# A change to a kernel

A Trainium2 kernel in raw Bass. Each change is traced through the code before it is run; then its result is given, and at the end why.

## The inputs

From the reference program:

~~~python
D_MODEL = 1024
BATCH = 1
SEQ = 1024
DEPTH = 1
DEC_BATCH = 8
DEC_SEQ = 1
PAST_LEN = 2048
PAGE_SIZE = 128
NSA_HEADS = 8
NSA_KV_HEADS = 2
NSA_HPG = NSA_HEADS // NSA_KV_HEADS
HEAD_DIM = 64
CMP_LEN = 32
CMP_STRIDE = 16
CMP_RATIO = CMP_LEN // CMP_STRIDE
CMP_HIDDEN = 256
SEL_BLOCK = 64
SEL_TOPK = 16
WINDOW = 512
Q_BLOCK = 128
SEL_BIG = 1e9
HG_HEADS = 4
HG_DK = 128
HG_DV = 128
HG_CHUNK = 64
REL_BUCKETS = 32
REL_MAX_DIST = 4096
D_FF = ((8 * D_MODEL // 3 + 127) // 128) * 128
CONV_W = 3
DN_ALPHA = (2.0 * DEPTH) ** 0.25
DN_BETA = (8.0 * DEPTH) ** -0.25
LN_EPS = 1e-5
NSA_QW = NSA_HEADS * HEAD_DIM
NSA_KVW = NSA_KV_HEADS * HEAD_DIM
HG_KW = HG_HEADS * HG_DK
HG_VW = HG_HEADS * HG_DV
IN_SIZES = (NSA_QW,) + (NSA_KVW,) * 6 + (3 * NSA_HEADS, HG_KW, HG_KW, HG_VW, HG_VW, 2 * D_MODEL)
D_IN = sum(IN_SIZES)
kernel_name = "nsa_hgrn2_parallel_deepnorm_adaln_step"
~~~

The reference program's inputs, by name, type and shape:

~~~text
x_prompt: float32 [1, 1024, 1024]
x_sample: float32 [8, 1, 1024]
cache_cmp_k: float32 [1, 160, 128, 2, 64]
cache_cmp_v: float32 [1, 160, 128, 2, 64]
cache_sel_k: float32 [1, 160, 128, 2, 64]
cache_sel_v: float32 [1, 160, 128, 2, 64]
cache_win_k: float32 [1, 8, 512, 2, 64]
cache_win_v: float32 [1, 8, 512, 2, 64]
state_hgrn: float32 [1, 8, 4, 128, 128]
state_ffn_conv: float32 [1, 8, 2, 2816]
page_table: int32 [8, 16]
c_prompt: float32 [1, 1024]
c_sample: float32 [8, 1024]
rel_table: float32 [32, 8]
hg_lower_bounds: float32 [2, 512]
w_ada: float32 [1, 1024, 6144]
b_ada: float32 [1, 6144]
w_in: float32 [1, 1024, 5400]
cmp_w1: float32 [1, 2, 2048, 256]
cmp_b1: float32 [1, 2, 256]
cmp_w2: float32 [1, 2, 256, 64]
cmp_b2: float32 [1, 2, 64]
cmp_pe: float32 [1, 2, 32, 64]
w_nsa_o: float32 [1, 512, 1024]
hg_norm_w: float32 [1, 128]
w_hg_o: float32 [1, 512, 1024]
w_out: float32 [1, 1024, 1024]
ln1_g: float32 [1, 1024]
ln1_b: float32 [1, 1024]
w_up: float32 [1, 1024, 2816]
w_gate: float32 [1, 1024, 2816]
conv_w: float32 [1, 3, 2816]
conv_b: float32 [1, 2816]
w_down: float32 [1, 2816, 1024]
ln2_g: float32 [1, 1024]
ln2_b: float32 [1, 1024]
~~~

## The kernel

This version passes the check below. Parts that the changes do not touch are left out, as marked.

~~~python
from contextlib import ExitStack
import math
import numpy as np
import concourse.bass as bass
from concourse import mybir
ALU = mybir.AluOpType
ACT = mybir.ActivationFunctionType
AX = mybir.AxisListType
F32 = mybir.dt.float32
F32R = mybir.dt.float32r
I32 = mybir.dt.int32
U32 = mybir.dt.uint32
P = 128
D = 1024
KD = D // P
L = 1024
NT = L // P
NB = 8
T = L + NB
PAST = 2048
HEADS, KV, HD = 8, 2, 64
HPG = HEADS // KV
GD = KV * HD
STRIDE, CLEN = 16, 32
# ... lines 25 to 29 left out
NCD = CH - 1
NCP = L // STRIDE - 1
BUCKETS, MAXDIST = 32, 4096
HH, DK, DV = 4, 128, 128
# ... lines 34 to 45 left out
(Z_Q, Z_KC, Z_VC, Z_KS, Z_VS, Z_KW, Z_VW, Z_GATE, Z_QH, Z_FH, Z_IH, Z_GH, Z_MERGE) = [
    sum(SIZES[:i]) for i in range(len(SIZES))]
# ... lines 48 to 57 left out
def constants():
# ... lines 59 to 66 left out
    ends = np.arange(NCD) * STRIDE + CLEN - 1
# ... lines 68 to 71 left out
    row = np.arange(NB * HEADS)
# ... lines 73 to 87 left out
def build(nc, a, o):
# ... lines 89 to 91 left out
    def sem(name):
        if name in stores:
            return stores[name]
        held.append(nc.alloc_semaphore(name))
        return held[-1]
# ... lines 97 to 100 left out
    def sb(where, name, shape, dt=F32, side=None):
        return where.enter_context(nc.sbuf_tensor(name, shape, dt, side=side))
    with ExitStack() as ctx:
        PS = ctx.enter_context(nc.psum_tensor("PS", [P, 8, 512], F32))
        m = {}
        m["ident"] = sb(ctx, "ident", [P, P])
# ... lines 107 to 113 left out
        m["x1"] = nc.dram_tensor("x1_rows", [T, D], F32)
# ... lines 115 to 117 left out
        with ExitStack() as left:
            with ExitStack() as att:
                with ExitStack() as h:
# ... lines 121 to 124 left out
                    m["kv"] = sb(att, "kv", [P, NT + 1, 6 * GD + 3 * HEADS], side="right")
                    m["qT"] = sb(att, "qT", [P, 4, T], side="right")
                    m["ksT"] = sb(att, "ksT", [P, T], side="right")
                    m["kwT"] = sb(att, "kwT", [P, T], side="right")
                    m["bg"] = sb(att, "bg", [P, NT + 1, 3 * HEADS], side="right")
                    project_attention(nc, a, o, m, PS, sem)
                m["kcTp"] = sb(att, "kcTp", [P, P], side="right")
                m["vcp"] = sb(att, "vcp", [P, GD], side="right")
                with ExitStack() as dec:
                    m["kcT"] = sb(dec, "kcT", [P, NB, NCD], side="right")
                    m["vc"] = sb(dec, "vc", [P, NB, GD], side="right")
                    m["Qz"] = sb(dec, "Qz", [P, NB * 72], side="right")
                    m["Qd"] = sb(dec, "Qd", [P, NB * HEADS], side="right")
                    m["rows"] = sb(dec, "cache_rows", [P, NB], I32, side="right")
                    compress(nc, a, o, m, PS, sem)
                    m["oT"] = sb(left, "oT", [P, 4, T])
                    top = nc.sbuf_top - 4 * KV * (W_TOEP + W_WTOEP)
                    m["toep"] = nc.alloc_sbuf_tensor_at("toeplitz_0", [P, KV, W_TOEP + W_WTOEP], F32, offset=top)
                    m["toep_at"] = top
                    decode_attention(nc, a, o, m, PS, sem)
# ... lines 145 to 150 stand in the diff
                map0 = nc.sbuf_base
                def at(name, shape, offset, dt=F32):
                    return nc.alloc_sbuf_tensor_at(name, shape, dt, offset=map0 + offset)
                m["h_low"] = at("part_lo", [P, KD, T], 110208)
                m["h_low0"] = at("h_lo_first", [P, T], 59552)
                m["iv"] = at("iv", [P, NT + 1, HH * DV], 0)
                m["ss"] = at("ss", [P, (NT + 1) * HH], 18432)
                qkl = at("q_k_logf", [P, HH, 3, T], 63680)
                m["qh"], m["kk"], m["lf"] = (qkl[:, :, x, :] for x in range(3))
                small = nc.alloc_sbuf_tensor_at("dec_columns", [P, 4, HH * NB], F32, offset=ada_at)
                m["fd"], m["qd"], m["kd"], m["eend"] = (small[:, x, :].rearrange("p (h b) -> p h b", h=HH) for x in range(4))
                m["hl"] = [m["h_low0"][:, :]] + [m["h_low"][:, k, :] for k in range(1, KD)]
                project_hgrn(nc, a, o, m, PS, sem, at, nc.alloc_sbuf_tensor_at("scan_keep", [P, P], F32, offset=low_at))
                m["hl"] = [m["h_low"][:, k, :] for k in range(KD)]
                m["nref"] = nc.alloc_sbuf_tensor_at("minus_middle", [P, HH, NT], F32, offset=low_at + 1024)
                m["state"] = nc.alloc_sbuf_tensor_at("state", [P, 2, DV], F32, offset=low_at)
# ... lines 167 to 173 left out
            m["w_high"] = [m["w_out_hi"][:, k, :] for k in range(6)] + [m["w_out_hi2"][:, k, :] for k in range(2)]
# ... lines 175 to 177 left out
        def low(name, shape, offset, dt=F32):
            return nc.alloc_sbuf_tensor_at(name, shape, dt, offset=low0 + offset)
# ... lines 180 to 182 left out
        ff = {x: sem("fu_" + x) for x in ("mm_done", "hi_done", "lo_done")}
        ff["raw_in"] = [sem(f"fu_raw_in{i}") for i in range(3)]
# ... lines 185 to 188 left out
    def __init__(self, eng, sem, n=0):
        self.eng, self.sem, self.n = eng, sem, n
# ... lines 191 to 200 left out
def modulation_and_norm(nc, a, o, m, PS, sem):
    ident, adaT, hTh, hTl, epsc, cT, bT, gsum = (m[x] for x in ("ident", "adaT", "hTh", "hTl", "epsc", "cT", "bT", "gsum"))
    w_dram = a["w_ada"][0].rearrange("(k p) n -> p k n", p=P)
    consts_in, c_in, x_in = sem("m_consts_in"), sem("m_c_in"), [sem("m_x_in0"), sem("m_x_in1")]
    WR = 3
    w_in = [sem(f"m_w_in{i}") for i in range(WR)]
# ... lines 207 to 211 left out
    with ExitStack() as st:
        def sb(name, shape, dt=F32):
            return st.enter_context(nc.sbuf_tensor(name, shape, dt))
# ... lines 215 to 224 left out
        rows = [P] * NT + [NB]
        block = st.enter_context(nc.Block())
        @block.sync
        def _(sp):
# ... lines 229 to 237 left out
            for n, ch in enumerate(early):
                if n >= WR:
                    sp.wait_ge(ada_done, n - WR + 1)
                sp.dma_start(w[:, n % WR], w_dram[:, :, 512 * ch:512 * ch + 512]).then_inc(w_in[n % WR], 16)
        @block.tensor
        def _(pe):
# ... lines 244 to 250 left out
            def rows_of(n):
                pe.wait_ge(w_in[n % WR], 16 * (n // WR + 1))
# ... lines 253 to 287 left out
        def _(act):
# ... lines 289 to 295 left out
            def row_copy(n):
# ... lines 297 to 299 left out
                act.activation(arow[:, n % 2, :], PS[:, 6 + n % 2, :], ACT.Copy).then_inc(row_read, 1)
# ... lines 301 to 310 left out
        def _(v):
# ... lines 312 to 317 left out
            for part, mine in enumerate((range(4), range(4, NT + 1))):
# ... lines 319 to 333 left out
                for t in mine:
                    r = rows[t]
                    v.tensor_scalar(x[0:r, t, :], x[0:r, t, :], mv[0:r, t, 0:1], sd[0:r, t:t + 1],
                                    ALU.subtract, ALU.mult).then_inc(xn_ready, 1)
# ... lines 338 to 346 left out
            def high(k, c):
                v.tensor_copy(hTh[:, k, c].bitcast(F32R), hT[:, k, c]).then_inc(hi_done, 1)
# ... lines 349 to 370 left out
def r32(ap):
    return ap.bitcast(F32R)
class SplitWeights:
    def __init__(self, nc, st, sem, name, width, placed=None):
        if placed is None:
            self.raw = st.enter_context(nc.sbuf_tensor(name + "_raw", [P, 2, 4, width], F32))
            self.hi = st.enter_context(nc.sbuf_tensor(name + "_hi", [P, 2, KD, width], F32))
            self.lo = st.enter_context(nc.sbuf_tensor(name + "_lo", [P, 2, KD, width], F32))
# ... lines 379 to 381 left out
        self.raw_in = [sem(name + "_raw_in0"), sem(name + "_raw_in1")]
        self.hi_done, self.lo_done = sem(name + "_hi_done"), sem(name + "_lo_done")
    def room(self, sp, half):
        if half >= 2:
            sp.wait_ge(self.lo_done, half - 1)
    def high(self, act, u, landed, free=None, cols=256):
        if free is not None:
            act.wait_ge(*free)
        for s in range(2):
            act.wait_ge(self.raw_in[s], landed)
            act.activation(r32(self.hi[:, u % 2, 4 * s:4 * s + 4, 0:cols]), self.raw[:, s, :, 0:cols], ACT.Copy).then_inc(self.hi_done, 1)
    def low(self, pool, u, landed, cols=256):
        for s in range(2):
            pool.wait_ge(self.hi_done, 2 * u + s + 1)
            pool.wait_ge(self.raw_in[s], landed)
            k = slice(4 * s, 4 * s + 4)
            pool.tensor_tensor(r32(self.lo[:, u % 2, k, 0:cols]), self.raw[:, s, :, 0:cols], self.hi[:, u % 2, k, 0:cols],
                               ALU.subtract).then_inc(self.lo_done, 1)
    def ready(self, pe, u):
        pe.wait_ge(self.lo_done, 2 * u + 2)
def product(pe, out, left, right, tiles):
    for k in range(tiles):
        (lh, ll), (rh, rl) = left(k), right(k)
        for i, (x, y) in enumerate(((lh, rh), (lh, rl), (ll, rh))):
            last = pe.matmul(out, r32(x), r32(y), start=k + i == 0, stop=k == tiles - 1 and i == 2)
    return last
def products(pe, PS, events, weights, mm_done, even_read, odd_read, h_in=()):
    unit = -1
    for e, (u, left, right, rows, cols) in enumerate(events):
        if u != unit:
            unit = u
            weights.ready(pe, u)
        if e < len(h_in):
            pe.wait_ge(h_in[e], 32)
        if e >= 8:
            pe.wait_ge(odd_read if e % 2 else even_read, e // 2 - 3)
        product(pe, PS[0:rows, e % 8, 0:cols], left, right, KD).then_inc(mm_done, 1)
W3 = T // 3
def of_h(m, t0, cols):
    return lambda k: (m["hTh"][:, k, t0:t0 + cols], m["hl"][k][:, t0:t0 + cols])
def of_w(weights, u, c0, cols):
    return lambda k: (weights.hi[:, u % 2, k, c0:c0 + cols], weights.lo[:, u % 2, k, c0:c0 + cols])
def project_attention(nc, a, o, m, PS, sem):
    kv, qT, ksT, kwT, bg, ident = (m[x] for x in ("kv", "qT", "ksT", "kwT", "bg", "ident"))
    w_dram = a["w_in"][0].rearrange("(k p) n -> p k n", p=P)
    mm_done, spilled = sem("pa_mm_done"), sem("pa_spilled")
    even_read, odd_read, kT_done, kT_read, stored = (sem("pa_" + x) for x in ("even_read", "odd_read", "kT_done", "kT_read", "stored"))
    with ExitStack() as st:
        UW = 2 * GD + 3 * HEADS
        weights = SplitWeights(nc, st, sem, "w_att", UW)
        units = [(Z_KC, 2 * GD), (Z_KS, 2 * GD), (Z_KW, UW), (Z_Q, 2 * GD), (Z_Q + P, 2 * GD)]
        events, dst = [], []
        for u, (z0, cols) in enumerate(units[:3]):
# ... lines 435 to 442 left out
        ends = [sum(e[0] <= u for e in events) for u in range(len(units))]
        NEV = len(events)
# ... lines 445 to 447 left out
        def _(sp):
            for u, (z0, cols) in enumerate(units):
                for s in range(2):
                    weights.room(sp, 2 * u + s)
                    if z0 < Z_KC:
                        wq = weights.raw[:, s, :, 0:cols].rearrange("p k (j g c) -> p k j g c", j=2, g=KV)
                        for g in range(KV):
                            for k in range(4):
                                src = w_dram[:, 4 * s + k, z0 + 256 * g:z0 + 256 * g + P].rearrange("p (j c) -> p j c", j=2)
                                sp.dma_start(wq[:, k, :, g], src).then_inc(weights.raw_in[s], 16)
                    else:
                        sp.dma_start(weights.raw[:, s, :, 0:cols], w_dram[:, 4 * s:4 * s + 4, z0:z0 + cols]).then_inc(weights.raw_in[s], 16)
# ... lines 460 to 462 left out
            sp.wait_ge(even_read, (KVQ + 1) // 2)
            sp.wait_ge(odd_read, KVQ // 2)
# ... lines 465 to 483 left out
        def _(pe):
            products(pe, PS, events, weights, mm_done, even_read, odd_read)
            pe.wait_ge(even_read, (NEV + 1) // 2)
            pe.wait_ge(odd_read, len(events) // 2)
# ... lines 488 to 497 left out
        def read(eng, e, done):
            eng.wait_ge(mm_done, e + 1)
# ... lines 500 to 509 left out
        def _(act):
# ... lines 511 to 518 left out
            act.wait_ge(odd_read, KVQ // 2)
            act.wait_ge(even_read, (NEV + 1) // 2)
# ... lines 521 to 529 left out
        def _(v):
# ... lines 531 to 533 left out
            for n, (dstT, c0, cols) in enumerate(((ksT, 0, 512), (ksT, 512, 512), (kwT, 0, 512), (kwT, 512, 512), (ksT, L, NB), (kwT, L, NB))):
                v.wait_ge(kT_done, n + 1)
                v.tensor_copy(dstT[:, c0:c0 + cols], PS[:, n, 0:cols]).then_inc(kT_read, 1)
def compress(nc, a, o, m, PS, sem):
    ident, kcT, vc, kcTp, vcp, Qz, Qd, qT, rowsI = (m[x] for x in ("ident", "kcT", "vc", "kcTp", "vcp", "Qz", "Qd", "qT", "rows"))
# ... lines 539 to 541 left out
    loads, units = [], []
# ... lines 543 to 551 left out
    RING = 4
    w_in, small_in, pt_in = [sem("cp_w1_in0"), sem("cp_w1_in1")], sem("cp_small_in"), sem("cp_pages_in")
    raw_in = [sem(f"cp_raw_in{i}") for i in range(RING)]
# ... lines 555 to 559 left out
    with ExitStack() as st:
        def sb(name, shape, dt=F32):
            return st.enter_context(nc.sbuf_tensor(name, shape, dt))
        raw = sb("raw", [P, RING, STRIDE * GD])
# ... lines 564 to 799 left out
        def _(act):
            def gelu(u):
                which = units[u][0]
                nb, c, nc_ = shape(u)
                for hh in range(2):
# ... lines 805 to 807 left out
                    act.activation(m2[:, hh, 0:nb * c], PS[:, 3, 0:nb * c], ACT.Copy).then_inc(m2_read, 1)
                    if hh and u in late_at:
# ... lines 810 to 813 left out
                        act.activation(arow[:, :], PS[:, 7, :], ACT.Copy).then_inc(wa_read, 1)
# ... lines 815 to 827 left out
        def _(v):
# ... lines 829 to 856 left out
            def first_difference(n):
# ... lines 858 to 862 left out
                v.tensor_tensor(e[:, :, c], e[:, :, c], od[:, :, c], ALU.subtract).then_inc(d1_done, 1)
# ... lines 864 to 920 left out
def decode_attention(nc, a, o, m, PS, sem):
    ident, kv, ksT, kwT, bg, kcT, vc, Qz, Qd, rowsI, oT = (m[x] for x in (
        "ident", "kv", "ksT", "kwT", "bg", "kcT", "vc", "Qz", "Qd", "rows", "oT"))
# ... lines 924 to 939 left out
    with ExitStack() as st:
        def sb(name, shape, dt=F32):
            return st.enter_context(nc.sbuf_tensor(name, shape, dt))
# ... lines 943 to 957 left out
        S = sb("S_sel", [R, PAST + 1])
# ... lines 959 to 968 left out
        I = sb("imp_group", [R, PAST // SELB])
# ... lines 970 to 1013 left out
        def _(pe):
            def bias_piece(i):
                c0, cols = pieces[i]
                if i >= 3:
                    pe.wait_ge(bias_read, i - 2)
                pe.matmul(PS[0:R, 1 + i % 3, 0:cols], tab64, oh[:, c0:c0 + cols], start=True, stop=True).then_inc(bias_mm, 1)
# ... lines 1020 to 1057 left out
            for i, (c0, cols) in enumerate(rev_pieces):
                if i >= 2:
                    pe.wait_ge(rev_read, i - 1)
                pe.matmul(PS[0:HEADS, 1 + i % 2, 0:cols], tab[UP, :], oh_p[:, c0:c0 + cols], start=True, stop=True).then_inc(rev_mm, 1)
# ... lines 1062 to 1094 left out
        def _(act):
            act.dma_start(oh[:, 0:B_WIN], a["c_oh_dec"][:, 0:B_WIN]).then_inc(far_oh_in, 16)
            def bias_piece(i):
                c0, cols = pieces[i]
                act.wait_ge(bias_mm, i + 1)
                act.activation(bias[:, c0:c0 + cols], PS[0:R, 1 + i % 3, 0:cols], ACT.Copy).then_inc(bias_read, 1)
# ... lines 1101 to 1108 left out
            for b in range(NB):
# ... lines 1110 to 1112 left out
                act.activation(KwT[:, b % 2, :], PS[:, 1 + b % 2, :], ACT.Copy).then_inc(kwT_read, 1)
            for n, (c0, cols) in enumerate(rev_pieces):
                act.wait_ge(rev_mm, n + 1)
                act.activation(revS[:, c0:c0 + cols], PS[0:HEADS, 1 + n % 2, 0:cols], ACT.Copy).then_inc(rev_read, 1)
# ... lines 1117 to 1119 left out
        def _(v):
# ... lines 1121 to 1202 left out
            for g in range(KV):
                r = slice(HD * g, HD * g + HD)
                src = PS[r, 7, 0:2 * P].rearrange("p (b h) -> p b h", h=32)[:, :, HPG * g:HPG * g + HPG]
                v.tensor_copy(oT[r, :, L:T], src.rearrange("p b j -> p j b")).then_inc(o_done, 1)
def prompt_attention(nc, a, o, m, PS, sem):
    ident, kv, ksT, kwT, bg, kcTp, vcp, qT, oT = (m[x] for x in ("ident", "kv", "ksT", "kwT", "bg", "kcTp", "vcp", "qT", "oT"))
    assert L // SELB <= TOPK
    steps = [(j, i) for j in range(HPG) for i in range(NT)]
# ... lines 1211 to 1218 left out
    for n, (j, i) in enumerate(steps):
        for g in range(KV):
            first.append(len(groups))
            mine = tiles(i)
            groups += [(q, mine[q:q + 4]) for q in range(0, len(mine), 4)]
            if g == KV - 1:
                groups.append((0, [("k", x) for x in range(3)]))
    first.append(len(groups))
    (dve, qk_done, scored, exp_done, coef_done, spread_done, tr_done, even_read, odd_read, pv_done,
# ... lines 1228 to 1233 stand in the diff
            return st.enter_context(nc.sbuf_tensor(name, shape, dt))
        above, below = m["toep_at"] + 4 * KV * (W_TOEP + W_WTOEP), nc.sbuf_base
        TB1 = nc.alloc_sbuf_tensor_at("toeplitz_1", [P, KV, W_TOEP], F32, offset=above)
        WB1 = [nc.alloc_sbuf_tensor_at("toeplitz_win_1", [P, W_WTOEP], F32, offset=above + 4 * KV * W_TOEP), sb("toeplitz_win_1b", [P, W_WTOEP])]
        toep = m["toep"]
        TB = [[toep[:, g, 0:W_TOEP] for g in range(KV)], [TB1[:, g, :] for g in range(KV)]]
        WB = [[toep[:, g, W_TOEP:] for g in range(KV)], [WB1[g][:, :] for g in range(KV)]]
        S_, W_, C_ = 0, L, L + WIN + P
        SW = L + WIN + 2 * P
        S = sb("scores", [P, 2, KV, SW])
        PT = sb("PT", [P, 2, KV, 14 * P])
        mn = sb("mins_p", [P, 2, 3, KV])
        sm = sb("sums_p", [P, 2, 3, KV])
        cf = sb("coef_p", [P, 2, 3, KV])
        spread = sb("coef_spread", [P, 3 * KV, HD])
        cT = sb("coef_T", [P, 3, P])
        assert nc.sbuf_base <= m["toep_at"]
        block = st.enter_context(nc.Block())
        @block.sync
        def _(sp):
            for j in range(1, HPG):
                if j >= 2:
                    sp.wait_ge(scored, 4 * NT * (j - 1))
                for g in range(KV):
                    h = HPG * g + j
                    t = bass.AP(m["rev"], h * NREV, [[1, P], [1, W_TOEP]])
# ... lines 1260 to 1265 stand in the diff
            def add_branches(n):
                j, i = steps[n]
                pool.wait_ge(o_scaled, n + 1)
                pool.tensor_tensor(cT[:, 0, :], cT[:, 0, :], cT[:, 1, :], ALU.add).then_inc(pool_own, 1)
                pool.wait_ge(pool_own, n + 1)
                pool.tensor_tensor(oT[:, j, P * i:P * i + P], cT[:, 0, :], cT[:, 2, :], ALU.add).then_inc(o_added, 1)
            for n in range(NS):
                pool.wait_ge(coef_done, n + 1)
                if n:
                    pool.wait_ge(tr_done, first[KV * n])
                pool.tensor_copy(spread[:, :, :], cf[:, n % 2].rearrange("p x g -> p (x g)")[:, :, None].to_broadcast([P, 3 * KV, HD]))\
# ... lines 1277 to 1282 stand in the diff
        def _(pe):
            def query(n, g):
                j, i = steps[n]
                return qT[HD * g:HD * g + HD, j, P * i:P * i + P]
            def full_scores(n):
                i = steps[n][1]
                keys = P * (i + 1)
                last = [None, None]
                for c in range(0, keys, 512):
                    e = min(c + 512, keys)
                    for g in range(KV):
                        if n and c == 0:
                            pe.wait_ge(scored, 4 * (n - 1) + 3 + g)
# ... lines 1296 to 1298 left out
            def near_scores(n):
                i = steps[n][1]
                w0, nw = P * window(i)[0], P * len(window(i))
                for c in range(0, nw, 512):
                    e = min(c + 512, nw)
                    for g in range(KV):
                        if c == 0:
                            pe.wait_ge(scored, 4 * n + 1 + g)
# ... lines 1307 to 1309 left out
            def transposes(n, g):
# ... lines 1311 to 1313 left out
                for G in range(first[KV * n + g], first[KV * n + g + 1]):
                    if G >= 3:
                        e = G - 3
                        pe.wait_ge(odd_read if e % 2 else even_read, e // 2 + 1)
# ... lines 1318 to 1330 left out
            def values(n):
                i = steps[n][1]
                G = first[KV * (n + 1)]
                pe.wait_ge(even_read, (G + 1) // 2)
                pe.wait_ge(odd_read, G // 2)
# ... lines 1336 to 1359 left out
        def copy_groups(eng, n, g, odd, done):
            for G in range(first[KV * n + g], first[KV * n + g + 1]):
# ... lines 1362 to 1365 left out
                if mine[0][0] == "k":
# ... lines 1367 to 1369 left out
                    (eng.tensor_copy(d, s) if odd else eng.activation(d, s, ACT.Copy)).then_inc(done, 1)
# ... lines 1371 to 1374 left out
                (eng.tensor_copy(d, s) if odd else eng.activation(d, s, ACT.Copy)).then_inc(done, 1)
        @block.scalar
        def _(act):
# ... lines 1378 to 1380 left out
            def full(n, g):
                act.wait_ge(scored, 4 * n + g + 1)
# ... lines 1383 to 1385 left out
            def near(n, g):
                act.wait_ge(scored, 4 * n + g + 3)
# ... lines 1388 to 1393 left out
            for n in range(NS):
                if n + 1 < NS:
                    for g in range(KV):
                        full(n + 1, g)
                copy_groups(act, n, 0, 0, even_read)
                if n + 1 < NS:
                    near(n + 1, 0)
# ... lines 1401 to 1406 stand in the diff
            def back(tiles_, n, g, at, step, count):
                ap = tiles_[steps[n][0] % 2][g]
                return bass.AP(ap.tensor, ap.offset + at, [list(ap.ap[0]), [-step, count]])
            def score(n, g, x, src, bias, c, cols):
                return v.tensor_tensor_reduce(S[:, n % 2, g, c:c + cols], src, bias, 1.0, 0.1 * BIG, ALU.add, ALU.min, mn[:, n % 2, x, g:g + 1])
            def full(n, g):
                j, i = steps[n]
# ... lines 1414 to 1421 left out
                score(n, g, 1, PS[:, 2 * g:2 * g + 2, :].rearrange("p a b -> p (a b)")[:, 0:nk], back(TB, n, g, nk - 1, 1, nk), S_, nk)\
                    .then_inc(scored, 1)
            def near(n, g):
# ... lines 1425 to 1430 left out
                score(n, g, 0, PS[:, 2 * g + 1, P:P + nc_], back(TB, n, g, P * (i + 1) - CLEN, STRIDE, nc_), C_, nc_).then_inc(scored, 1)
# ... lines 1432 to 1441 left out
            def outputs(n):
                v.wait_ge(pv_done, n + 1)
                G = first[KV * (n + 1)]
                v.wait_ge(even_read, (G + 1) // 2)
                v.wait_ge(odd_read, G // 2)
# ... lines 1447 to 1453 left out
            for n in range(NS):
# ... lines 1455 to 1457 left out
                copy_groups(v, n, 0, 1, odd_read)
# ... lines 1459 to 1463 left out
                copy_groups(v, n, 1, 1, odd_read)
# ... lines 1465 to 1467 left out
def project_hgrn(nc, a, o, m, PS, sem, at, keep):
    iv, ohT, qh, kk, lf, fd, qd, kd, ident = (m[x] for x in ("iv", "ohT", "qh", "kk", "lf", "fd", "qd", "kd", "ident"))
    w_dram = a["w_in"][0].rearrange("(k p) n -> p k n", p=P)
    h_in = [sem(f"ph_h_in{n}") for n in range(3)]
    mm_done, even_read, odd_read, lb_in, lb_mm, lb_ready, lb_exp, dve, sig_done, f_ready, ln_done = (sem("ph_" + x) for x in (
        "mm_done", "even_read", "odd_read", "lb_in", "lb_mm", "lb_ready", "lb_exp", "dve", "sig_done", "f_ready", "ln_done"))
    with ExitStack() as st:
        weights = SplitWeights(nc, st, sem, "w_hg", 256, (at("w_hg_raw", [P, 2, 4, 256], 18592), at("w_hg_parts", [P, 2, 2, KD, 256], 26784)))
# ... lines 1476 to 1512 stand in the diff
            for u in range(len(units)):
                for e in range(NEV):
                    if events[e][0] == u and e % 2 == 0:
# ... lines 1516 to 1531 stand in the diff
            for n in range(3):
                c = slice(W3 * n, W3 * n + W3)
# ... lines 1534 to 1546 stand in the diff
            own.then(v.tensor_tensor(lb[:, 0, :], lbT[:, 0:HH], lbT[:, HH:2 * HH], ALU.max))
            own.then(v.tensor_tensor(lbT[:, 0:HH], lbT[:, 0:HH], lb[:, 0, :], ALU.subtract))
            v.tensor_tensor(lbT[:, HH:2 * HH], lbT[:, HH:2 * HH], lb[:, 0, :], ALU.subtract).then_inc(lb_ready, 1)
            v.wait_ge(lb_exp, 1)
            own.then(v.tensor_tensor(lb[:, 0, :], lbT[:, 0:HH], lbT[:, HH:2 * HH], ALU.add))
            own.then(v.reciprocal(lb[:, 0, :], lb[:, 0, :]))
            own.then(v.tensor_tensor(lb[:, 1, :], lbT[:, 0:HH], lb[:, 0, :], ALU.mult))
            own.then(v.tensor_scalar(lb[:, 2, :], lb[:, 1, :], -1.0, 1.0, ALU.mult, ALU.add))
            for e in range(1, NEV, 2):
# ... lines 1556 to 1572 stand in the diff
                        chunk = lf[:, h, P * c:P * c + P]
                        v.tensor_tensor_scan(chunk, keep[:, :], chunk, 0.0, ALU.mult, ALU.add)
def hgrn_and_merge(nc, a, o, m, PS, sem, at):
    ident, iv, ss, qh, kk, lf, fd, qd, kd, eend, S, epsc, ohT = (m[x] for x in (
        "ident", "iv", "ss", "qh", "kk", "lf", "fd", "qd", "kd", "eend", "state", "epsc", "ohT"))
    G, G1, oh, ol, branch = m["mix"], m["G1"], m["hTh"], m["h_low"], (m["oT"], m["ohT"])
    LEV = 7
# ... lines 1580 to 1589 left out
    h_rest, gate_done, gate_read = (sem("mg_" + x) for x in ("h_rest", "mm_done", "read"))
    o_hi, o_low, mm_done, first, second, mixed = (sem("mx_" + x) for x in ("o_hi", "o_low", "mm_done", "first", "second", "mixed"))
# ... lines 1592 to 1594 left out
    w_dram = a["w_in"][0].rearrange("(k p) n -> p k n", p=P)
    with ExitStack() as st:
# ... lines 1597 to 1608 left out
        weights = SplitWeights(nc, st, sem, "w_merge", 256, (at("w_merge_raw", [P, 2, 4, 256], 66048), at("w_merge_parts", [P, 2, 2, KD, 256], 77184)))
        block = st.enter_context(nc.Block())
        jobs = 9 * HH
        NG = 2 * D // 256
        NU = NG + D // 256
        RING = 6
# ... lines 1615 to 1618 left out
        events = [(u, j, n, b) for u in range(NU - NG) for j in range(2) for n in range(3) for b in range(2)]
# ... lines 1620 to 1636 left out
        def _(sp):
# ... lines 1638 to 1640 left out
            def gate_weights(u):
                for x in range(2):
                    weights.room(sp, 2 * u + x)
                    z = Z_MERGE + 256 * u
                    sp.dma_start(weights.raw[:, x], w_dram[:, 4 * x:4 * x + 4, z:z + 256]).then_inc(weights.raw_in[x], 16)
# ... lines 1646 to 1674 left out
            for u in range(NG, NU):
                c = slice(256 * (u - NG), 256 * (u - NG) + 256)
                weights.room(sp, 2 * u)
                for g in range(KV):
                    sp.dma_start(weights.raw[HD * g:HD * g + HD, 0], nsa[g][:, :, c]).then_inc(weights.raw_in[0], 16)
                weights.room(sp, 2 * u + 1)
                for x in range(2):
                    sp.dma_start(weights.raw[:, 1, 2 * x:2 * x + 2], hg[:, 2 * x:2 * x + 2, c]).then_inc(weights.raw_in[1], 16)
# ... lines 1683 to 1690 left out
        def _(pool):
# ... lines 1692 to 1710 left out
            for k in (0, KD - 1):
                pool.dma_start(r32(m["h_low"][:, k, :]), r32(m["h_lo_dram"][:, k, :])).then_inc(h_rest, 16)
            def out_low(n):
# ... lines 1714 to 1716 left out
                high = wo_hi[:, k, :] if k < 6 else wo_hi2[:, k - 6, :]
                pool.tensor_tensor(r32(wo_lo[:, k, :]), wo_raw[:, k, :], high, ALU.subtract).then_inc(wo_low, 1)
# ... lines 1719 to 1726 left out
        def _(pe):
# ... lines 1728 to 1743 left out
            def gate(e, passes):
                u, j, n = gates[e]
                w, x = of_w(weights, u, P * j, P), of_h(m, W3 * n, W3)
                for p in passes:
                    for k in range(KD):
                        (wh, wl), (hh, hl) = w(k), x(k)
                        left, right = ((wh, hh), (wl, hh), (wh, hl))[p]
# ... lines 1751 to 1846 left out
            for e, (u, j, n, b) in enumerate(events):
# ... lines 1848 to 1859 left out
                product(pe, PS[:, e % 8, 0:W3], lambda k: w(4 * b + k), lambda k: (oh[:, 4 * b + k, c], ol[:, 4 * b + k, c]), 4)\
                    .then_inc(mm_done, 1)
        @block.scalar
        def _(act):
# ... lines 1864 to 1890 left out
            for J in range(9 * (HH + 1)):
# ... lines 1892 to 1894 left out
                if h and w == 0:
# ... lines 1896 to 1900 left out
                    act.activation(KdT[:, :, :], src, ACT.Copy).then_inc(kdT_done, 1)
# ... lines 1902 to 1910 left out
            def split(n):
# ... lines 1912 to 1915 left out
                for b in range(2):
                    act.activation(r32(oh[:, 4 * b:4 * b + 4, c]), branch[b][:, :, c], ACT.Copy).then_inc(o_hi, 1)
            for e, (u, j, n) in enumerate(gates):
# ... lines 1919 to 1923 left out
                act.activation((G, G1)[k // KD][:, k % KD, W3 * n:W3 * n + W3], PS[:, e % RING, 0:W3], ACT.Sigmoid).then_inc(gate_read, 1)
# ... lines 1925 to 1938 left out
            def out_high(n):
# ... lines 1940 to 1945 left out
                high = wo_hi[:, k, :] if k < 6 else wo_hi2[:, k - 6, :]
                act.activation(r32(high), wo_raw[:, k, :], ACT.Copy).then_inc(wo_high, 1)
# ... lines 1948 to 1954 left out
        def _(v):
            own = Count(v, dve)
            def diff(J):
# ... lines 1958 to 1961 left out
                if w < LEV:
# ... lines 1963 to 1966 left out
                    v.tensor_tensor(e1, b1, ref, ALU.subtract).then_inc(diff_done, 1)
                    own.wait()
                else:
                    b3, e3 = (t.rearrange("p (c n) -> p c n", n=P) for t in (b, E[:, J % 3]))
                    v.tensor_tensor(e3, b3[:, :, P - 1:P].to_broadcast([P, NT, P]), b3, ALU.subtract).then_inc(diff_done, 1)
# ... lines 1972 to 2080 left out
def output_projection(nc, a, o, m, PS, sem, low):
    ident, adaT, mix, epsc, x1, h2h, h2l, w_high, w_low = (m[x] for x in ("ident", "adaT", "mix", "epsc", "x1", "h2h", "h2l", "w_high", "w_low"))
    raw, wgh, wgl, cw, oldT = (m[x] for x in ("ff_raw", "ff_wh", "ff_wl", "ff_cw", "ff_old"))
# ... lines 2084 to 2093 left out
    rows = [P if t < NT else NB for t in seq]
    DQ = D // 4
    LO, HI = slice(0, 512), slice(512, D)
    with ExitStack() as st:
# ... lines 2098 to 2177 left out
            def transpose(s):
                r = rows[s]
                pe.wait_ge(norm2_done, s + 1)
                if s >= 2:
                    pe.wait_ge(h2_done, s - 1)
                    if s - 2 == LASTS:
                        pe.wait_ge(h2_half, 1)
                for k in range(KD):
                    out = PS[:, 4 + pair(s) + k // 4, P * (k % 4):P * (k % 4) + r] if s != DEC else PS[:, 4 + pair(s), NB * k:NB * k + NB]
                    last = pe.transpose(out, z[0:r, P * k:P * k + P], ident[0:r, 0:r])
                last.then_inc(tr_done, 1)
# ... lines 2189 to 2231 left out
        def _(act):
# ... lines 2233 to 2246 left out
            def high(s):
                act.wait_ge(h2_done, s + 1)
                if s == LASTS:
                    act.wait_ge(h2_half, 1)
                full, hi, lo = modulated(s)
                act.activation(hi.bitcast(F32R), full, ACT.Copy).then_inc(h2_hi, 1)
# ... lines 2253 to 2271 left out
        def _(pool):
            def lower(s):
                full, hi, lo = modulated(s)
# ... lines 2275 to 2294 left out
        def _(v):
# ... lines 2296 to 2369 left out
            full, hi, lo = modulated(s)
# ... lines 2371 to 2373 left out
def ffn(nc, a, o, m, PS, sem, low):
    ident, adaT, epsc, x1, h2h, h2l = (m[x] for x in ("ident", "adaT", "epsc", "x1", "h2h", "h2l"))
    RAW, GRP, AR = 3, 3, 4
    raw_in, mm_done, hi_done, lo_done = (m["ff_sems"][x] for x in ("raw_in", "mm_done", "hi_done", "lo_done"))
# ... lines 2378 to 2389 left out
    W3 = T // 3
    TP = tuple((W3 * n, W3) for n in range(3))
    rows = [slice(0, P)] * NT + [slice(64, 64 + NB)]
    tiles = [NT] + list(range(NT))
    units = [("up", 0), ("gate", 0)]
    for f in range(FT):
        units += [("up", f + 1), ("gate", f + 1)] * (f + 1 < FT) + [("down", f)]
    unit = {u: n for n, u in enumerate(units)}
# ... lines 2398 to 2401 left out
    NG = len(groups)
    order = []
# ... lines 2404 to 2416 left out
    before = [("up", 0, 0), ("up", 0, 1), ("gate", 0, 0), ("gate", 0, 1)]
    outputs = before + [(kind, x, n) for kind, x in order for n in range(pieces[kind]) if (kind, x, n) not in before]
    at = {out: e for e, out in enumerate(outputs)}
    with ExitStack() as st:
        def sb(name, shape, dt=F32):
            return st.enter_context(nc.sbuf_tensor(name, shape, dt))
        raw, wgh, wgl, cw, oldT = (m[x] for x in ("ff_raw", "ff_wh", "ff_wl", "ff_cw", "ff_old"))
# ... lines 2424 to 2456 left out
        def _(sp):
# ... lines 2458 to 2483 left out
            for n, t in enumerate(tiles):
# ... lines 2485 to 2487 left out
                dst = o["y_p"][0, P * t:P * t + P, :] if t < NT else o["y_s"][:, 0, :]
# ... lines 2489 to 2584 left out
        def _(act):
            def high(kind, f):
                n = unit[kind, f]
                if kind == "down":
                    act.wait_ge(w_scaled, f + 1)
                    if f >= GRP:
                        down_done(act, group_of[f - GRP])
                    act.activation(r(wdh[:, f % GRP, :]), wds[:, :], ACT.Copy).then_inc(hi_done, 1)
                else:
                    act.wait_ge(raw_in[n % RAW], 16 * (n // RAW + 1))
                    if f:
                        act.wait_ge(mm_done, at[kind, f - 1, 2] + 1)
                    act.activation(r(wgh[:, int(kind == "gate"), :, :]), raw[:, n % RAW, :].rearrange("p (k n) -> p k n", k=KD),
                                   ACT.Copy).then_inc(hi_done, 1)
# ... lines 2599 to 2806 left out
~~~

## The check

Each version is built for the chip and then run in the instruction-level simulator with its race detector on. The run must end, and the outputs must be finite and agree with the reference within bounds. A version can fail by a data race, a semaphore race, a deadlock, NaN or inf, wrong values, a read of memory that it has not written, or a refusal by the build. The simulator fills memory that was never written with NaN and refuses most reads of bytes that still belong to an earlier tile.

## Change 1, to the kernel above

~~~diff
--- before.py
+++ after.py
@@ -145,6 +145,8 @@
                 m["ohT"] = sb(left, "ohT", [P, HH, T])
                 hg = left.enter_context(ExitStack())
                 m["hTh"] = sb(hg, "h_hi_2", [P, KD, T])
+                m["w_first"] = [nc.alloc_sbuf_tensor_at("w_hg_first_" + x, [P, KD, P], F32, offset=m["toep_at"] + i)
+                                for x, i in (("raw", 0), ("hi", 4 * KD * P), ("lo", 0))]
                 prompt_attention(nc, a, o, m, PS, sem)
             give_back()
             with hg:
@@ -1228,6 +1230,8 @@
      o_scaled, o_added, pool_own, c_clear) = (sem("pt_" + x) for x in (
          "dve", "qk_done", "scored", "exp_done", "coef_done", "spread_done", "tr_done",
          "even_read", "odd_read", "pv_done", "o_scaled", "o_added", "pool_own", "c_clear"))
+    w_raw, w_hi, w_lo = m["w_first"]
+    w_in, w_high, w_low = (sem("pt_w_" + x) for x in ("in", "high", "low"))
     toep_in, h_in = [sem("pt_toep_in0"), sem("pt_toep_in1")], sem("pt_h_in")
     with ExitStack() as st:
         def sb(name, shape, dt=F32):
@@ -1260,6 +1264,8 @@
                     u = bass.AP(m["rev"], h * NREV + R_TOEP, [[1, P], [1, W_WTOEP]])
                     sp.dma_start(TB[j % 2][g], t).then_inc(toep_in[j % 2], 16)
                     sp.dma_start(WB[j % 2][g], u).then_inc(toep_in[j % 2], 16)
+            sp.wait_ge(scored, 4 * NT * (HPG - 1))
+            sp.dma_start(w_raw[:, :, :], a["w_in"][0].rearrange("(k p) n -> p k n", p=P)[:, :, Z_GH:Z_GH + P]).then_inc(w_in, 16)
         @block.gpsimd
         def _(pool):
             pool.dma_start(r32(m["hTh"][:, :, :]), r32(m["h_hi_dram"][:, :, :])).then_inc(h_in, 16)
@@ -1277,6 +1283,10 @@
                     .then_inc(spread_done, 1)
                 if n:
                     add_branches(n - 1)
+                if n == NT * (HPG - 1) + 3:
+                    pool.wait_ge(w_high, 1)
+                    pool.wait_ge(w_in, 16)
+                    pool.tensor_tensor(r32(w_lo[:, :, :]), w_raw[:, :, :], w_hi[:, :, :], ALU.subtract).then_inc(w_low, 1)
             add_branches(NS - 1)
             pool.wait_ge(h_in, 16)
         @block.tensor
@@ -1401,6 +1411,9 @@
                 copy_groups(act, n, 1, 0, even_read)
                 if n + 1 < NS:
                     near(n + 1, 1)
+                if n == NT * (HPG - 1) + 2:
+                    act.wait_ge(w_in, 16)
+                    act.activation(r32(w_hi[:, :, :]), w_raw[:, :, :], ACT.Copy).then_inc(w_high, 1)
         @block.vector
         def _(v):
             own = Count(v, dve)
@@ -1476,37 +1489,74 @@
         lbR = at("lb_rows", [2 * HH, P], 113216)
         lbT = at("lbT", [P, 2 * HH], 113728)
         lb = at("lb", [P, 3, HH], 113760)
-        units = [z + 256 * i for z in (Z_FH, Z_QH, Z_GH, Z_IH) for i in range(2)]
+        first_hi, first_lo = m["w_first"][1:]
+        units = [Z_GH, Z_GH + P] + [z + 256 * i for z, i in ((Z_FH, 0), (Z_FH, 1), (Z_QH, 0), (Z_QH, 1), (Z_GH, 1), (Z_IH, 0), (Z_IH, 1))]
+        heads = [(ohT, 0), (ohT, 1), (kk, 0), (kk, 2), (qh, 0), (qh, 2), (ohT, 2)]
+        width = [P, P] + [256] * 7
+        def w_first(k):
+            return first_hi[:, k, :], first_lo[:, k, :]
         events, dst = [], []
-        for u in range(6):
-            for j in range(2):
+        for u, (out, h) in enumerate(heads):
+            for j in range(width[u] // P):
                 for n in range(3):
-                    events.append((u, of_w(weights, u, P * j, P), of_h(m, W3 * n, W3), P, W3))
-                    dst.append((kk, qh, ohT)[u // 2][:, 2 * (u % 2) + j, W3 * n:W3 * n + W3])
-        for u in range(6, 8):
+                    events.append((u, of_w(weights, u - 1, P * j, P) if u else w_first, of_h(m, W3 * n, W3), P, W3))
+                    dst.append(out[:, h + j, W3 * n:W3 * n + W3])
+        for u in range(7, 9):
             for t in range(NT + 1):
                 r = P if t < NT else NB
-                events.append((u, of_h(m, P * t, r), of_w(weights, u, 0, 256), r, 256))
-                dst.append(iv[0:r, t, 256 * (u % 2):256 * (u % 2) + 256])
+                events.append((u, of_h(m, P * t, r), of_w(weights, u - 1, 0, 256), r, 256))
+                dst.append(iv[0:r, t, 256 * (u - 7):256 * (u - 7) + 256])
         ends = [sum(e[0] <= u for e in events) for u in range(len(units))]
         NEV = len(events)
         block = st.enter_context(nc.Block())
         @block.sync
         def _(sp):
             sp.dma_start(lbR[:, :], a["hg_lower_bounds"].rearrange("l (h p) -> (l h) p", p=P)).then_inc(lb_in, 16)
-            for u, z0 in enumerate(units):
+            for u in range(1, len(units)):
                 for s in range(2):
-                    weights.room(sp, 2 * u + s)
-                    sp.dma_start(weights.raw[:, s], w_dram[:, 4 * s:4 * s + 4, z0:z0 + 256]).then_inc(weights.raw_in[s], 16)
+                    weights.room(sp, 2 * (u - 1) + s)
+                    sp.dma_start(weights.raw[:, s, :, 0:width[u]], w_dram[:, 4 * s:4 * s + 4, units[u]:units[u] + width[u]])\
+                        .then_inc(weights.raw_in[s], 16)
         @block.tensor
         def _(pe):
+            def high_passes(e):
+                u, left, right, rows, cols = events[e]
+                for k in range(KD):
+                    (lh, ll), (rh, rl) = left(k), right(k)
+                    pe.matmul(PS[0:rows, e, 0:cols], r32(lh), r32(rh), start=k == 0, stop=False)
+                    pe.matmul(PS[0:rows, e, 0:cols], r32(ll), r32(rh), start=False, stop=False)
+            def low_pass(e):
+                u, left, right, rows, cols = events[e]
+                for k in range(KD):
+                    last = pe.matmul(PS[0:rows, e, 0:cols], r32(left(k)[0]), r32(right(k)[1]), start=False, stop=k == KD - 1)
+                last.then_inc(mm_done, 1)
+            for e in range(3):
+                high_passes(e)
             pe.wait_ge(lb_in, 16)
             pe.transpose(PS[:, 7, 0:2 * HH], lbR[:, :], ident[0:2 * HH, 0:2 * HH]).then_inc(lb_mm, 1)
+            pe.wait_ge(h_in[0], 32)
+            low_pass(0)
+            weights.ready(pe, 0)
+            for e in range(3, 6):
+                high_passes(e)
+            for n in range(1, 3):
+                pe.wait_ge(h_in[n], 32)
+                low_pass(n)
+            for e in range(3, 6):
+                low_pass(e)
             pe.wait_ge(lb_ready, 1)
-            products(pe, PS, events, weights, mm_done, even_read, odd_read, h_in)
+            unit = 1
+            for e in range(6, NEV):
+                u, left, right, rows, cols = events[e]
+                if u != unit:
+                    unit = u
+                    weights.ready(pe, u - 1)
+                if e >= 8:
+                    pe.wait_ge(odd_read if e % 2 else even_read, e // 2 - 3)
+                product(pe, PS[0:rows, e % 8, 0:cols], left, right, KD).then_inc(mm_done, 1)
         @block.scalar
         def _(act):
-            weights.high(act, 0, 16)
+            weights.high(act, 0, 16, None, P)
             act.wait_ge(lb_ready, 2)
             act.activation(lbT[:, :], lbT[:, :], ACT.Exp).then_inc(lb_exp, 1)
             weights.high(act, 1, 32)
@@ -1516,16 +1566,16 @@
                         act.wait_ge(mm_done, e + 1)
                         r, cols = events[e][3:]
                         act.activation(dst[e], PS[0:r, e % 8, 0:cols], ACT.Copy).then_inc(even_read, 1)
-                if u + 2 < len(units):
-                    weights.high(act, u + 2, 16 * (u + 3), (mm_done, ends[u]))
-                if u == 3:
-                    act.wait_ge(odd_read, ends[1] // 2)
+                if 1 <= u and u + 2 < len(units):
+                    weights.high(act, u + 1, 16 * (u + 2), (mm_done, ends[u]))
+                if u == 4:
+                    act.wait_ge(odd_read, ends[3] // 2)
                     act.activation(kk[:, :, :], kk[:, :, :], ACT.Sigmoid).then_inc(sig_done, 1)
-                if u == 5:
+                if u == 6:
                     act.wait_ge(f_ready, 1)
                     act.activation(lf[:, :, :], lf[:, :, :], ACT.Ln).then_inc(ln_done, 1)
-                    act.wait_ge(even_read, ends[5] // 2)
-                    act.wait_ge(odd_read, ends[5] // 2)
+                    act.wait_ge(even_read, ends[6] // 2)
+                    act.wait_ge(odd_read, ends[6] // 2)
                     act.activation(ohT[:, :, :], ohT[:, :, :], ACT.Silu)
         @block.gpsimd
         def _(pool):
@@ -1534,13 +1584,13 @@
                 pool.dma_start(r32(m["h_low0"][:, c]), r32(m["h_lo_dram"][:, 0, c])).then_inc(h_in[n], 16)
                 pool.dma_start(r32(m["h_low"][:, 1:KD, c]), r32(m["h_lo_dram"][:, 1:KD, c])).then_inc(h_in[n], 16)
             pool.wait_ge(weights.lo_done, 2)
-            for u in range(1, len(units)):
+            for u in range(1, len(units) - 1):
                 weights.low(pool, u, 16 * (u + 1))
         @block.vector
         def _(v):
             own = Count(v, dve)
             own(v.memset(keep[:, :], 1.0))
-            weights.low(v, 0, 16)
+            weights.low(v, 0, 16, P)
             v.wait_ge(lb_mm, 1)
             v.tensor_copy(lbT[:, :], PS[:, 7, 0:2 * HH]).then_inc(lb_ready, 1)
             v.wait_ge(lb_ready, 1)
@@ -1556,17 +1606,20 @@
                 v.wait_ge(mm_done, e + 1)
                 r, cols = events[e][3:]
                 v.tensor_copy(dst[e], PS[0:r, e % 8, 0:cols]).then_inc(odd_read, 1)
-                if e == ends[4] - 1:
+                if e == ends[5] - 1:
                     v.wait_ge(sig_done, 1)
                     for h in range(HH):
                         own(v.tensor_scalar(lf[:, h, :], kk[:, h, :], lb[:, 2, h:h + 1], lb[:, 1, h:h + 1], ALU.mult, ALU.add))
                     own.wait()
                     own(v.tensor_scalar(kk[:, :, :], lf[:, :, :], -1.0, 1.0, ALU.mult, ALU.add))
                     own(v.tensor_copy(fd[:, :, :], lf[:, :, L:T]))
-                    own(v.tensor_copy(qd[:, :, :], qh[:, :, L:T]))
                     own.wait()
                     v.tensor_copy(kd[:, :, :], kk[:, :, L:T]).then_inc(f_ready, 1)
-                h = (e - ends[5] - 3) // 2
+                if e == ends[6] - 1:
+                    v.wait_ge(even_read, ends[5] // 2)
+                    v.wait_ge(odd_read, ends[5] // 2)
+                    v.tensor_copy(qd[:, :, :], qh[:, :, L:T])
+                h = (e - ends[6] - 3) // 2
                 if 0 <= h < HH:
                     v.wait_ge(ln_done, 1)
                     for c in range(NT):
~~~

### Trace

1. The hunks in order.
- `build`: `m["w_first"]`, three [P, 8, 128] fp32 tensors at `toep_at` + 0 (raw), + 4096 (hi), + 0 (lo).
- `prompt_attention`: semaphores `pt_w_in/high/low`. SP loads raw after `scored` 96, Activation writes hi after step 26, Pool writes lo in step 27.
- `project_hgrn` tables: 9 units, the first two 128 wide; `SplitWeights` index becomes u-1; `dst` order is ohT, kk, qh, ohT, iv.
- SP loop, PE prologue in banks 0..5 and 7, Activation thresholds, Pool range, DVE thresholds, and the move of the `qd` copy.

2. Are the bytes at `toep_at` free when SP writes them? `toep` holds `TB[0]`, `WB[0]`, read for even j, so last for j = 2. There are NT = 8 steps per j and 4 `scored` increments per step (`4 * n + g + 1`, `4 * n + g + 3`). The new `wait_ge(scored, 4 * NT * (HPG - 1))` is 96, which is every step of j = 0..2. Steps of j = 3 read `TB[1]`. Lookahead to step 24 is j = 3 as well. The toeplitz load for j = 2 was consumed before those scores. Ordered.

3. Do the three parts clash? hi covers 4096..8191. raw and lo share 0..4095: the Pool subtract reads and writes the same element positions. Activation reads raw first; Pool waits `w_high` 1 and `w_in` 16. `toep` must hold `nk` = 1024 columns for each of two groups, so 8192 bytes is inside it. Outputs are written through `r32`, as the operands of the `r32` matmuls in this kernel are. Both compute engines are legal on SBUF.

4. Can the new waits stall? Activation waits for `w_in` after `near(27, 1)`, which needs `scored` beyond 108, so SP has already passed 96. Pool in step 27 has passed `coef_done` 28, which rests on step 27's sums, so Activation has finished its exponentials of step 27. It has still only to reach the copy. Pool has already issued spread 27 and `add_branches(26)`, so nothing of that step is held back. NS = 32, so n = 26 and 27 exist. No cycle.

5. Does `w_first` survive into the next block? Right-side sizes: kv 28512, qT 16512, ksT and kwT 4128 each, bg 864, kcTp and vcp 512 each: 55168. The dec group is 4064 + 4096 + 2304 + 256 + 32 = 10752 with NCD = 127. With widths 1024 and 640, the part of the second toeplitz set placed above `toep` takes 8192 + 2560 = 10752, and `toep` 13312. These widths and `CH`, from which NCD follows, are inferred, since their lines are left out. Then `toep_at` = top - 79232. `h_low` ends at map0 + 110208 + 33024 = map0 + 143232, which must fit below the top, so `toep_at` - map0 is at least 64000. `h_low0` ends at 63680 and the weight parts at 59552, so both lie below. `qkl` covers 63680..113216 and does overlap `w_first`.

6. Who writes `qkl` first? Events 0..5 go to `ohT`. Event 6 is the first into `kk`, copied after `mm_done` 7. PE reads `w_first` only in events 0..2, and matmuls complete in order. `lf` is written at e = 29 and `qh` from event 18. The reordered unit list closes this overlap. `keep` at `low_at` and `dec_columns` at `ada_at` sit at addresses whose lines are left out.

7. PE prologue. `high_passes(0..2)` starts banks 0, 1, 2 from `hTh`, which Pool waited for in the previous block. Transpose goes to bank 7. `low_pass(0)` follows `h_in[0]` 32, `high_passes(3..5)` follows `ready(pe, 0)`, then lows 1 and 2 follow their `h_in`, then 3..5. `start` is true only at k = 0, each open group has its own bank, so by the PSUM page of the Trainium skill no group clears another's bits. `mm_done` rises in event order. Bank 7 is next written at e = 7, after `lb_ready` 1. e = 8 waits `even_read` 1, and e = 9 waits `odd_read` 1.

8. Weight slots. ends = 3, 6, 12, 18, 24, 30, 36, 45, 54. `high(2)` waits `mm_done` 6, the end of unit 1, which used slot 0. `high(5)` waits 24, and the last, `high(7)`, waits 36 and raw 128. Landed 16(u+2) matches load number u+2. Pool's range 1..7 covers all remaining indices, and `ready(pe, 7)` needs `lo_done` 16. Unit 1 uses 128 columns in load, high, low and matmul alike.

9. Does Sigmoid at u = 4 see all of `kk`? Odd events to 17 give `odd_read` 9 = ends[3] // 2. Activation's own e = 16 is not covered through `mm_done` 24, since PE's e = 22 waits only `even_read` 8, that is e = 14. Is it covered elsewhere? `high(5)` just before waits `raw_in[0]` 96. That load needed `room(10)`: `lo_done` 9, which needed `hi_done` 9, from `high(4)`, issued behind e = 16 on Activation's FIFO. Completion is therefore carried to the Sigmoid.

10. Ln, Silu, DVE. At e = 29 DVE waits `sig_done`; Activation reached it needing `mm_done` 24 and odd 9 only. Ln waits `f_ready`. Silu waits 18 and 18, all 36 head events. The `qd` copy at e = 35 waits even 15 and odd 15, covering events up to 29, the last of `qh`. Scans: e = 39, 41, 43, 45 give h = 0..3, after `ln_done`. `fd` and `kd` keep their `own.wait()`.

11. Do iv columns hold? u = 7 gives 0..255, u = 8 gives 256..511. Matmul shapes are as before.

12. Weighing. The riskiest new access is `w_first` inside both the toeplitz table and `q_k_logf`. `scored` 96 closes one side, and event 6 being the first `kk` write, behind `mm_done` 7, closes the other. The left-out widths and low addresses are the remaining uncertainty. The forecast is that the version passes.

Verdict before the run: it passes the check (chance of passing: 84 in 100).

### Result

The version passed the check. It also gave the right result on a Trainium2 chip.

## Why change 1 passed

A near version failed with a data race:

~~~text
RaceCondition: Single-core race (core 0)
READ(toeplitz_0_3909) without proper synchronization with prior op WRITE(w_hg_first_raw_4473) that updates pt_w_in to 16, but this READ only waited on pt_w_in >= 0. The prior op is SDMA packets on HWDGE queue of SP (qSPDynamicHW) engines 0,1,2,3,4,5,6,7,8,9,10,11,12,13,14,15 (#111 on engine 0).
Prior Instruction I-4481 :  SP DMACopy out=[dt.float32@w_hg_first_raw_4473_set:[[2048, 128], [256, 8], [1, 256]]] in=[dt.float32@w_in_set+2840:[[5400, 128], [691200, 8], [1, 256]]] queue=qSPDynamicHW mode=Copy oob_is_err=True cce_op=AluOpType.bypass single_packet=False ant_dge_precooked=True  update:S[pt_w_in]+=16
[cut]
~~~

From that version to this one (the hunks that bear on the fault; 8 others are left out):

~~~diff
--- before.py
+++ after.py
@@ -146,6 +146,6 @@
                 hg = left.enter_context(ExitStack())
                 m["hTh"] = sb(hg, "h_hi_2", [P, KD, T])
-                m["w_first"] = [nc.alloc_sbuf_tensor_at("w_hg_first_" + x, [P, KD, 256], F32, offset=nc.sbuf_base + 63168 + 8192 * i)
-                                for i, x in enumerate(("raw", "hi", "lo"))]
+                m["w_first"] = [nc.alloc_sbuf_tensor_at("w_hg_first_" + x, [P, KD, P], F32, offset=m["toep_at"] + i)
+                                for x, i in (("raw", 0), ("hi", 4 * KD * P), ("lo", 0))]
                 prompt_attention(nc, a, o, m, PS, sem)
             give_back()
@@ -1252,10 +1252,8 @@
         spread = sb("coef_spread", [P, 3 * KV, HD])
         cT = sb("coef_T", [P, 3, P])
-        print("BASE", nc.sbuf_base, m["toep_at"], nc.sbuf_top)
         assert nc.sbuf_base <= m["toep_at"]
         block = st.enter_context(nc.Block())
         @block.sync
         def _(sp):
-            sp.dma_start(w_raw[:, :, :], a["w_in"][0].rearrange("(k p) n -> p k n", p=P)[:, :, Z_GH:Z_GH + 256]).then_inc(w_in, 16)
             for j in range(1, HPG):
                 if j >= 2:
@@ -1267,4 +1265,6 @@
                     sp.dma_start(TB[j % 2][g], t).then_inc(toep_in[j % 2], 16)
                     sp.dma_start(WB[j % 2][g], u).then_inc(toep_in[j % 2], 16)
+            sp.wait_ge(scored, 4 * NT * (HPG - 1))
+            sp.dma_start(w_raw[:, :, :], a["w_in"][0].rearrange("(k p) n -> p k n", p=P)[:, :, Z_GH:Z_GH + P]).then_inc(w_in, 16)
         @block.gpsimd
         def _(pool):
@@ -1284,5 +1284,5 @@
                 if n:
                     add_branches(n - 1)
-                if n == 3:
+                if n == NT * (HPG - 1) + 3:
                     pool.wait_ge(w_high, 1)
                     pool.wait_ge(w_in, 16)
@@ -1412,5 +1412,5 @@
                 if n + 1 < NS:
                     near(n + 1, 1)
-                if n == 1:
+                if n == NT * (HPG - 1) + 2:
                     act.wait_ge(w_in, 16)
                     act.activation(r32(w_hi[:, :, :]), w_raw[:, :, :], ACT.Copy).then_inc(w_high, 1)
~~~

It could break most easily where the early weights borrow `toep`. The raw part and the toeplitz table share bytes from `toep_at`, and DVE reads `TB[0]` and `WB[0]` for even j.

SP now first executes `sp.wait_ge(scored, 4 * NT * (HPG - 1))`, which is 4 * 8 * 3 = 96. The 96th increment comes from the last near score of step 23, the last step of j = 2. Steps 24 to 31 use `TB[1]` and `WB[1]`. Activation's copy after step 26 and Pool's subtract in step 27 both wait for `w_in`.

The near version placed a 256-column raw tensor at `nc.sbuf_base + 63168` and issued its DMA at the head of the SP block. The message says a READ of `toeplitz_0_3909` had waited only for `pt_w_in >= 0` against the DMA write of `w_hg_first_raw_4473`. The reader is cut off; likely it is a DVE score. That pair also shows the old address lay on the table. The new address overlaps it too, so the `scored` wait is the protection.

The rule comes from the message and code: a DMA into borrowed bytes needs a wait or an explicit drain that covers their last reader, when that reader is a compute instruction of the same block. In the next block, `kk` is first written at event 6, after PE's last read of `w_first` in event 2.

The trace in hindsight. The forecast was right. Steps 2 and 6 decided it: `scored` 96 before the DMA, and event 6 as the first write over `w_first`.

Step 10 says the Sigmoid was reached "needing `mm_done` 24 and odd 9 only". False: `high(5)`, just before it, also waits for both `raw_in` semaphores to reach 96, as step 9 says for `raw_in[0]`. No cycle follows.

Step 5 rests on left-out widths and `CH`, and gives only a lower bound of 64000. It never tests whether `w_first` stays below `lb_rows` at 113216 and `h_low[:, 1:KD]` at 114336, which the SP and Pool DMAs fill early. The simulator pass settles that for the checker, along with the `low_at` and `ada_at` doubt in step 6. The chip result was right.

To carry over. When early-loaded data borrows the bytes of another table that a compute engine still reads in the same block, find that table's last reader and check that the DMA's issuing queue waits for its increment or a later one that covers it; then check the first writer over the borrowed bytes in the next block, bounding the address on both sides.
